# A change to a kernel

A Trainium2 kernel in raw Bass. Each change is traced through the code before it is run; then its result is given, and at the end why.

## The inputs

From the reference program:

~~~python
D_MODEL = 1024
BATCH = 1
SEQ = 2048
DEPTH = 1
ATTN_HEADS = 8
ATTN_KV_HEADS = 2
ATTN_HEAD_DIM = 64
ATTN_GROUP = ATTN_HEADS // ATTN_KV_HEADS
WINDOW = 128
ATTN_BLOCK = 128
ROT_DIM = ATTN_HEAD_DIM // 4
ROPE_THETA = 500000.0
ATTN_Q_WIDTH = ATTN_HEADS * ATTN_HEAD_DIM
ATTN_KV_WIDTH = ATTN_KV_HEADS * ATTN_HEAD_DIM
DN_HEADS = 4
DN_KEY_DIM = 128
DN_VAL_DIM = 128
DN_CONV = 4
DN_CHUNK = 64
DN_K_WIDTH = DN_HEADS * DN_KEY_DIM
DN_V_WIDTH = DN_HEADS * DN_VAL_DIM
DN_CONV_DIM = 2 * DN_K_WIDTH + DN_V_WIDTH
MIX_WIDTH = ATTN_Q_WIDTH + DN_V_WIDTH
FFN_HIDDEN = ((-(-8 * D_MODEL // 3) + 255) // 256) * 256
NORM_EPS = 1e-6
IN_SPLIT_SIZES = (ATTN_Q_WIDTH, ATTN_KV_WIDTH, ATTN_KV_WIDTH, DN_CONV_DIM,
                  DN_HEADS, DN_HEADS, DN_V_WIDTH, D_MODEL, D_MODEL)
IN_WIDTH = sum(IN_SPLIT_SIZES)
kernel_name = "hybrid_swa_sink_gdn_swiglu_adaln"
F32 = jnp.float32
_drawn_inputs = setup_inputs
def setup_inputs(seed: int = 0) -> dict:
    key = jax.random.key(seed)
    ks = jax.random.split(key, 24)
    D = D_MODEL
    def nrm(k, shape, fan_in):
        return jax.random.normal(k, shape, F32) * (fan_in ** -0.5)
    def gain(k, shape):
        return 1.0 + 0.02 * jax.random.normal(k, shape, F32)
    x = jax.random.normal(ks[0], (BATCH, SEQ, D), F32)
    c = jax.random.normal(ks[1], (BATCH, D), F32)
    offset = jax.random.randint(ks[2], (BATCH, 1), 0, 4096, dtype=jnp.int32)
    positions = offset + jnp.arange(SEQ, dtype=jnp.int32)[None, :]
    dt = jnp.exp(jax.random.uniform(ks[13], (DEPTH, DN_HEADS), F32,
                                    jnp.log(0.001), jnp.log(0.1)))
    return {
        "x": x,
        "c": c,
        "positions": positions,
        "ada_w": nrm(ks[3], (DEPTH, D, 6 * D), D),
        "ada_b": 0.01 * jax.random.normal(ks[4], (DEPTH, 6 * D), F32),
        "norm1_g": gain(ks[5], (DEPTH, D)),
        "w_in": nrm(ks[6], (DEPTH, D, IN_WIDTH), D),
        "conv_w": nrm(ks[7], (DEPTH, DN_CONV, 1, DN_CONV_DIM), DN_CONV),
        "q_norm_g": gain(ks[8], (DEPTH, ATTN_HEAD_DIM)),
        "k_norm_g": gain(ks[9], (DEPTH, ATTN_HEAD_DIM)),
        "sinks": 0.5 * jax.random.normal(ks[10], (DEPTH, ATTN_HEADS), F32),
        "a_log": jnp.log(jax.random.uniform(ks[11], (DEPTH, DN_HEADS), F32, 1.0, 16.0)),
        "dt_bias": dt + jnp.log(-jnp.expm1(-dt)),
        "dn_norm_g": gain(ks[12], (DEPTH, DN_VAL_DIM)),
        "w_branch": nrm(ks[14], (DEPTH, MIX_WIDTH, D), ATTN_Q_WIDTH),
        "w_out": nrm(ks[15], (DEPTH, D, D), D),
        "norm2_g": gain(ks[16], (DEPTH, D)),
        "w_gate_up": nrm(ks[17], (DEPTH, D, 2 * FFN_HIDDEN), D),
        "w_down": nrm(ks[18], (DEPTH, FFN_HIDDEN, D), FFN_HIDDEN),
    }
def setup_inputs(seed=0):
    import zlib
    import numpy as np
    out = dict(_drawn_inputs(seed))
    spreads = {}
    factors = {'ada_b': 3.852,
     'norm1_g': 6.297,
     'q_norm_g': 36.043,
     'k_norm_g': 33.046,
     'sinks': 200.0,
     'dn_norm_g': 22.564,
     'norm2_g': 15.323}
    for name, (base, spread) in spreads.items():
        noise = np.random.default_rng([zlib.crc32(name.encode()), seed]).standard_normal(out[name].shape)
        drawn = base * np.exp(spread * noise) if base else spread * noise
        out[name] = __import__('jax').numpy.asarray(drawn.astype(out[name].dtype))
    for name, factor in factors.items():
        out[name] = (out[name] * factor).astype(out[name].dtype)
    return out
~~~

## The kernel

This version passes the check below. Parts that the changes do not touch are left out, as marked.

~~~python
import concourse.bass as bass
from concourse import mybir
import numpy as np
P = 128
D = 1024
SEQ = 2048
HEADS, KV_HEADS, HEAD_DIM = 8, 2, 64
GROUP = HEADS // KV_HEADS
ROT = HEAD_DIM // 4
THETA = 500000.0
DN_HEADS, DN_DIM, TAPS = 4, 128, 4
FFN = 2816
# ... lines 13 to 19 left out
DNT = 3 * DN_HEADS
# ... lines 21 to 34 left out
U_DN = 0
U_AT = U_DN + DNT
U_Z = U_AT + 2 * (ATW // 256)
U_GATE = U_Z + 4
U_BRANCH = U_GATE + 2 * KD
U_OUT = U_BRANCH + KD
U_PER = U_OUT + 8
RING = 3
assert U_PER % RING == 0
UW = 1024
# ... lines 45 to 52 left out
assert J_PER % 4 == 0
# ... lines 54 to 58 left out
def rank_of(which):
    return which - sum(w < which for w in N_OUT.values())
def adds_of(which):
    return KD - 2 if which in N_OUT.values() else KD - 1
def adds_before(which):
    return sum(adds_of(i) for i in range(which))
# ... lines 65 to 68 left out
J_BOTH = J_BA + 2
def sequence():
    units, banks = [], []
    for b in range(NB):
        units += [(U_DN + c, "third bank" if c == 2 else "bank") for c in range(DNT)]
        banks += ["A"] * (2 + DNT + J_BRANCH - J_AT) + ["V"] * (J_PER - J_BRANCH)
        for i in range(3):
            units += [(U_AT + 2 * i, "half"), (U_AT + 2 * i + 1, "two banks")]
        units += [(U_Z + h, "bank") for h in range(DN_HEADS)]
        units += [(U_GATE + i, "bank") for i in range(2 * KD)] + [(U_BRANCH + i, "two banks") for i in range(KD)]
        units += [(U_OUT + i, "bank") for i in range(8)]
    assert len(units) == NB * U_PER and len(banks) == NB * J_PER
    return units, banks
UNITS, BANKS = sequence()
def emptied(b, j, who):
    return BANKS[:b * J_PER + j].count(who)
def last_uses():
    found, j, halves = [], 0, 0
    for _, kind in UNITS:
        if kind == "half":
            halves += 1
            found.append(("half", halves))
        else:
            j += {"bank": 1, "two banks": 2, "third bank": 3}[kind]
# ... lines 93 to 98 stand in the diff
ADA_SUMS = (4, 5, 6, 7, 8, 9, 10, 11)
ADA_BUFFER = (0, 1, 2, 3, 0, 1, 0, 1, 0, 1, 0, 1)
ADA_LANDED = (16, 16, 16, 16, 48, 48, 80, 80, 112, 112, 144, 144)
ADA_BANK = (2, 3, 2, 3, 2, 2, 2, 2, 2, 2, 2, 2)
ADA_ISSUE = {4: (0,), 6: (1,), 18: (2,), 20: (3,)}
def gate_order():
    order = [(i, p) for p in (1, 2) for i in range(2)] + [(2, 1), (2, 2)]
    order += [(1, 5), (0, 5)] + [(i, p) for p in (6, 3, 7, 4) for i in range(2)]
    for i in range(2, NFT):
        order += [(i, 5)] + ([(i, 2)] if i > 2 else []) + [(i, 6), (i, 3), (i, 7)]
        if i + 1 < NFT:
            order.append((i + 1, 1))
        order.append((i, 4))
    return order
GATE_ORDER = gate_order()
GATE_AT = {step: n for n, step in enumerate(GATE_ORDER)}
N_GATE = len(GATE_ORDER)
DOWN_PRODUCTS = (1, 2, 6, 5, 7, 3, 4)
DOWN_ORDER = [(p, kk) for p in DOWN_PRODUCTS for kk in range(NPAIR)]
N_DOWN_STEPS = len(DOWN_ORDER)
N_STEPS = N_GATE + N_DOWN_STEPS
assert N_GATE == 7 * NFT and N_STEPS == 231
SUMMED = [p in (3, 5, 6, 7) for _, p in GATE_ORDER] + [p in (3, 6, 7) for p, _ in DOWN_ORDER]
N_SUMS = sum(SUMMED)
# ... lines 123 to 125 left out
def sums_upto(n):
    return sum(SUMMED[:n + 1])
# ... lines 128 to 142 left out
class Signal:
    def __init__(self, sem, per, before=0):
        self.sem, self.per, self.before = sem, per, before
    def at(self, b, n):
        return b * self.per + (self.before + n)
def layer_program(nc, x, cond, pos, ada_w, ada_bc, g1, g2, qkg, sinks, a_log, dt_bias, conv_w,
# ... lines 149 to 154 left out
    def at(name, shape, dt, offset):
        t = nc.alloc_sbuf_tensor_at(name, shape, dt, offset=offset)
        return t, offset + -(-int(np.prod(shape[1:])) * size[dt] // 32) * 32
# ... lines 158 to 160 left out
    w_raw = [sb(f"w_raw{s}", [P, UW]) for s in range(RING)]
    w_hi = [sb(f"w_hi{s}", [P, UW], fp32r) for s in range(RING)]
    w_lo = [sb(f"w_lo{s}", [P, UW], fp32r) for s in range(RING)]
# ... lines 164 to 199 left out
    raw_last, o = at("raw_last", [P, UW], fp32, place_z)
# ... lines 201 to 256 left out
    assert o <= zone1 + 3 * WQ
# ... lines 258 to 264 left out
    assert o <= zone5 - 2 * KD * BLK * 4
# ... lines 266 to 270 left out
    assert o <= top[0]
    td_raw = [at(f"td_raw{k}", [P, BLK], fp32, start + 2048 * k)[0] for k in range(6)]
    place_hi = start + RING * UW * 4
    place_lo = place_hi + RING * UW * 4
    fw_both, _ = at("fw_both", [P, 2, RING * UW], fp32r, place_hi)
# ... lines 276 to 310 left out
    nea = sb("nea", [P, DN_HEADS])
    al = sb("al", [P, DN_HEADS])
    snk = sb("snk", [P, HEADS])
    TH = [P, NT, DN_HEADS]
    g_e, g_b, g_nb, g_a, g_y, g_l, g_c, g_r, g_g, g_egc, g_dl, g_ed, g_ngc, g_negc, g_br, g_nbr, g_qe = [
        sb(f"g_{n}", TH) for n in ("e", "b", "nb", "a", "y", "l", "c", "r", "g", "egc", "dl", "ed", "ngc", "negc", "br",
                                   "nbr", "qe")]
    gcs = sb("gcs", [P, 2, NT, DN_HEADS])
    a_ss, a_rs = sb("a_ss", [P, HEADS + KV_HEADS]), sb("a_rs", [P, HEADS + KV_HEADS])
    a_mx, a_sm = sb("a_mx", [P, HEADS]), sb("a_sm", [P, HEADS])
    d_ss, d_rt = sb("d_ss", [P, 2 * DN_HEADS]), sb("d_rt", [P, DN_HEADS])
    d_rk = sb("d_rk", [P, DN_HEADS])
    o_ss, o_rs = sb("o_ss", [P, DN_HEADS]), sb("o_rs", [P, DN_HEADS])
    n_ss, n_rs = sb("n_ss", [P, NT]), sb("n_rs", [P, NT])
    d_bias = sb("d_bias", [P, 4])
    w_sa1 = sb("w_sa1", [P, FW])
    w_sa = (w_sa0, w_sa1)
    NPOS = SEQ // P
    pos_i, o = at("pos_i", [P, NPOS], i32, place_pos)
    pos_f, o = at("pos_f", [P, NPOS], fp32, o)
    ang, o = at("ang", [P, NPOS, ROT // 2], fp32, o)
    turn, o = at("turn", [P, NPOS, ROT // 2], fp32, o)
    ang_r, o = at("ang_r", [P, NPOS, ROT // 2], fp32, o)
    park_nt, park_at, park_kd, park_vr, image_t, image_u = [
# ... lines 335 to 340 stand in the diff
    mb = nc.alloc_psum_tensor("mb", [P, 4 * 512], fp32)
    def slot(b, u):
        return (b * U_PER + u) % RING
    def bank(j):
        return gb[:, (j % 4) * 512:(j % 4) * 512 + 512]
    def pair(j):
        return gb[:, (j % 4) * 512:(j % 4) * 512 + 1024].rearrange("p (t n) -> p t n", t=NT)
    def m(i, heads=4):
        return mb[:, i * 512:i * 512 + heads * P].rearrange("p (h n) -> p h n", h=heads)
    def ada_bank(turn):
        return mb[:, ADA_BANK[turn] * 512:ADA_BANK[turn] * 512 + 512]
    def ada_total(turn):
        return ada_sum[:, turn % 3, :]
    def halves(old):
        return mb[:, 0:1024].rearrange("p (b w n) -> p b w n", b=2, w=4)[:, :, 2 * old:2 * old + 2, :]
    def by_parity(ap):
        return ap.rearrange("p (a b) n -> p b a n", b=2)
    def heads_of(t):
        return slice(t * DN_HEADS, (t + 1) * DN_HEADS)
    def base_blocks(ap, n):
        return ap[n * BASE:(n + 1) * BASE, :, n * BASE:(n + 1) * BASE].rearrange("r q c -> q r c")
    def chain(c):
        return m(2) if c < 2 else m(1)
    def block_of(ap, r, c, n):
# ... lines 365 to 369 left out
    def sig(name, per, before=0):
        return Signal(nc.alloc_semaphore(name), per, before)
    w_loaded = [nc.alloc_semaphore(f"w_loaded{s}") for s in range(RING)]
# ... lines 373 to 380 left out
    def gate_raw(b, v):
        return raw_last if v % 4 == 3 else w_raw[(U_PER * (b + 1) + v % 4) % RING]
    def raw_loads(v):
        return 16 * (v // 4 + 1 + (v % 4 == 1))
    def part_slot(b, n):
        r = n + W_AHEAD
        return 2 * ((U_PER * (b + 1) + r // 2 - 1) % RING) + r % 2
# ... lines 388 to 405 left out
    w_high = sig("w_high", U_PER)
    w_ready = sig("w_ready", U_PER, RING)
# ... lines 408 to 413 left out
    n_added, n_stat, n_ms, n_pow, n_spread = [
        nc.alloc_semaphore(f"n_{s}") for s in ("added", "stat", "ms", "pow", "spread")]
# ... lines 416 to 429 left out
    tok_turned, d_sq, d_ssq, d_root, vr_ready, kd_ready, masked, gram, decays, f_ready, q_decayed = [
        sig(s, NT) for s in ("tok_turned", "d_sq", "d_ssq", "d_root", "vr_ready", "kd_ready", "masked", "gram", "decays",
                             "f_ready", "q_decayed")]
    parked = [sig(f"parked{k}", 128) for k in range(2)]
    gathered, imaged_t, imaged_u, first_t, first_u = [
        sig(s, 16 * NBASE) for s in ("gathered", "imaged_t", "imaged_u", "first_t", "first_u")]
    begun, inverted, transposed = sig("begun", 1), sig("inverted", 1), sig("transposed", 1)
    summed = sig("summed", 2 * NT)
    tri_loaded = [sig(f"tri_loaded{k}", 96) for k in range(2)]
    vr_loaded, ak_loaded = sig("vr_loaded", 64), sig("ak_loaded", 128)
    x_prod, x_ready, y_prod, t_merged, ks_prod, r_ready, x2_prod, x2_ready, up_prod, u_merged = [
        sig(s, NT) for s in ("x_prod", "x_ready", "y_prod", "t_merged", "ks_prod", "r_ready", "x2_prod", "x2_ready",
                             "up_prod", "u_merged")]
    z_prod, v_ready, kv_prod, s_ready = (sig("z_prod", NT), sig("v_ready", NT), sig("kv_prod", NT), sig("s_ready", NT, 1))
    o_sq, o_ssq, o_rstd, o_ready, o_turned, dn_saved = [
        sig(s, NT) for s in ("o_sq", "o_ssq", "o_rstd", "o_ready", "o_turned", "dn_saved")]
    oT_high, oT_ready = sig("oT_high", 2), sig("oT_ready", 2)
    gate_open, mg_full, mg_high, mg_ready = [sig(s, KD) for s in ("gate_open", "mg_full", "mg_high", "mg_ready")]
    p_sum, p_high, p_ready, p_used = (sig("p_sum", N_SUMS), sig("p_high", N_STEPS), sig("p_ready", N_STEPS),
                                      sig("p_used", N_STEPS))
    gate_acts, gate_sums = sig("gate_acts", len(ACT_TASKS)), sig("gate_sums", len(SUM_TASKS))
    spill_ready = sig("spill_ready", NPAIR)
    tk_raw, tp_raw, tk_high, tk_ready = sig("tk_raw", 8), sig("tp_raw", 8), sig("tk_high", 20), sig("tk_ready", 20)
    raw_in = [nc.alloc_semaphore(f"raw_in{k}") for k in range(6)]
# ... lines 454 to 463 stand in the diff
        nc.alloc_semaphore(s) for s in ("consts_in", "cond_in", "pool_set", "pos_in", "picks_set", "picks_summed", "w_ba_in")]
    ada_in = [nc.alloc_semaphore(f"ada_in{k}") for k in range(4)]
    c_silu, ada_rows, ada_kept, ada_done, ada_prod, ada_read, ang_done, sin_done, nea_exp = [
        nc.alloc_semaphore(s) for s in ("c_silu", "ada_rows", "ada_kept", "ada_done", "ada_prod", "ada_read", "ang_done",
                                        "sin_done", "nea_exp")]
    zeroed = nc.alloc_semaphore("zeroed")
    ada_half = [nc.alloc_semaphore(f"ada_half{k}") for k in range(4)]
    x_half = nc.alloc_semaphore("x_half")
    alone = nc.alloc_semaphore("alone")
    N_CONSTS, N_COND = 6, 4
    wq_first = [Signal(ada_half[k], 16, 16) for k in range(3)]
    wq_in = {1: Signal(ada_half[3], 48, 16), 2: Signal(x_half, 48, 16), 3: Signal(pos_in, 48, 16)}
    xd_in = [Signal(ada_in[k], 16, (144, 144, 16, 16)[k]) for k in range(4)]
# ... lines 477 to 484 stand in the diff
        eng.wait_ge(signal.sem, value)
        eng.sem_inc(alone, 1)
    x_t = x.rearrange("b k p n -> b p k n")
    out_t = out.rearrange("b k p n -> b p k n")
    with nc.Block() as block:
        @block.sync
        def _(sp):
            first_half, last_half = slice(0, 4), slice(4, 8)
            def load_piece(turn):
                k = ADA_BUFFER[turn]
                sp.dma_start(ada_buf[k][:, first_half, :], ada_w[ADA_PIECE[turn]][:, first_half, :]
                             ).then_inc(ada_half[turn] if turn < ADA_FIRST else ada_in[k], 16)
                sp.dma_start(ada_buf[k][:, last_half, :], ada_w[ADA_PIECE[turn]][:, last_half, :]).then_inc(ada_in[k], 16)
            def load_unit_at_once(u):
                sp.dma_start(w_raw[u][:, :], wstream[u]).then_inc(w_loaded[u], 16)
            load_piece(0)
            for s in (w_ready, full, half_done, silu_done, stored, s_ready):
                sp.sem_inc(s.sem, s.before)
            sp.dma_start(xs[:, first_half, :], x_t[0, :, first_half, :]).then_inc(x_half, 16)
            sp.dma_start(xs[:, last_half, :], x_t[0, :, last_half, :]).then_inc(x_loaded, 16)
            load_piece(1)
            load_unit_at_once(0)
            load_unit_at_once(1)
            load_piece(2)
            load_piece(3)
# ... lines 510 to 517 stand in the diff
                if former and former[-1] in ADA_ROWS:
                    sp.wait_ge(ada_rows, ADA_ROWS.index(former[-1]) + 1)
                elif former:
                    sp.wait_ge(ada_done, ADA_SUMS.index(former[-1]) + 1)
                if turn in (8, 9):
                    sp.wait_ge(v_evac, emptied(0, J_OUT, "V"))
                load_piece(turn)
            for dst, src in ((gains, qkg), (taps, conv_w), (dng, dn_g)):
                sp.dma_start(dst[:], src).then_inc(consts_in, 16)
            for dst, src in ((snk, sinks), (al, a_log), (dtb, dt_bias)):
                sp.dma_start(dst[:, :], src.to_broadcast([P, src.shape[1]])).then_inc(consts_in, 16)
            def clear_images():
                sp.wait_ge(pool_set, 1)
                for t in range(NT):
                    for image in (image_t, image_u):
                        sp.dma_start(image[:, heads_of(t), :], state[:, :, :]).then_inc(zeroed, 16)
            def park(b, t):
                sp.wait_ge(f_ready.sem, f_ready.at(b, t + 1))
                for kept, staged in ((park_nt, st_nt), (park_at, st_at), (park_kd, st_kd), (park_vr, st_vr)):
                    sp.dma_start(kept[:, heads_of(t), :], staged[t % 2][:, :, :]).then_inc(parked[t % 2].sem, 16)
            def gather(b):
                for k in range(2):
                    sp.wait_ge(parked[k].sem, parked[k].at(b, 128))
                for n in range(NBASE):
                    sp.dma_start(nt_c[n * NC:(n + 1) * NC, :, :], base_blocks(park_nt, n)).then_inc(gathered.sem, 16)
# ... lines 543 to 573 left out
            for b in range(NB):
                for u in range(U_PER):
# ... lines 576 to 600 left out
                    if u == U_OUT + 5:
# ... lines 602 to 616 left out
                        clear_images()
                    if b == 2 and u < RING:
                        sp.wait_ge(t_ready.sem, t_ready.at(0, (73, 75, 77)[u]))
                    if b or u >= RING:
                        load_unit(b, u)
                if b % 2 == 0:
                    continue
                be = b // 2
                def load_raw(v, tile=None):
                    sp.dma_start(gate_raw(b, v)[:, :], wgate[v if tile is None else tile]).then_inc(f_loaded[v % 4].sem, 16)
                def store_hidden(q):
                    sp.wait_ge(spill_ready.sem, spill_ready.at(be, q + 1))
                    sp.dma_start(park_t[be][q], spill[:, 0:7, :]).then_inc(spilled.sem, 16)
                def load_parts(n):
                    k = part_slot(b, n)
                    if n < PARTS:
                        sp.wait_ge(full.sem, full.at(b, J_OUT + (6, 7, 7, 8, 8, 6)[n]))
                    else:
                        sp.wait_ge(p_used.sem, p_used.at(be, n - PARTS + 1))
                    if n == 0:
                        for done in range(PARTS):
                            sp.wait_ge(parts_out[done].sem, parts_out[done].at(0, 16 * len(uses[done])))
                    sp.dma_start(fw_both[:, :, k * FW:k * FW + FW].bitcast(fp32), park_w[n]).then_inc(parts_in[k].sem, 16)
                if be == 0:
# ... lines 641 to 647 stand in the diff
                                sp.wait_ge(p_ready.sem, p_ready.at(be, GATE_AT[i - 2, 4 if v % 2 else 7] + 1))
                            load_raw(v, 4 if v == 1 else v)
                        if i == 1:
                            sp.wait_ge(p_ready.sem, p_ready.at(be, GATE_AT[2, 2] + 1))
                            load_raw(1)
                        if i % 2 and i >= 3:
                            q = i // 2 - 1
                            sp.wait_ge(spill_ready.sem, spill_ready.at(be, q + 1))
                            sp.dma_start(park_t[be][q], spill[:, 0:7, :]).then_inc(spilled.sem, 16)
                if be:
                    for n in range(N_GATE):
                        load_parts(n)
                        for q in range(NPAIR - 1):
                            if n == GATE_AT[2 * q + 1, 4] + 8:
                                store_hidden(q)
                    for k in range(PARTS):
                        sp.wait_ge(parts_in[k].sem, parts_in[k].at(0, 16 * len(uses[k])))
                pieces = (slice(0, 2), slice(2, 6), slice(6, NPAIR))
                def load_down(q, k):
                    sp.dma_start(wq[q][:, pieces[k], :], wdown[q][:, pieces[k], :]).then_inc(
                        wq_in[q].sem if q else wq_first[k].sem, 16)
                def load_hidden(step):
                    p, kk = DOWN_ORDER[step]
                    place = HIDDEN_AT[p]
                    k = raw_slot(step)
                    sp.dma_start(td_raw[k][:, :], park_t[be][kk, :, place, :]).then_inc(t_loaded[k].sem, 16)
# ... lines 674 to 715 left out
        def _(pool):
# ... lines 717 to 746 left out
            for b in range(NB):
# ... lines 748 to 776 left out
                def first_sums(b):
                    be = b // 2
                    if be == 0:
                        for v in (0, 2):
                            pool.wait_ge(f_loaded[v].sem, f_loaded[v].at(be, 16))
# ... lines 782 to 807 left out
                for c in (2, 3):
                    out_power(c)
                norm_power(N_NEXT[b])
                if b % 2:
                    norm_power(N_OUT[b])
                    first_sums(b)
                if b == 1:
                    norm_power(N_DOWN)
        @block.scalar
        def _(act):
            act.dma_start(cs[:], cond).then_inc(cond_in, 16)
            act.dma_start(cbias[:], ada_bc).then_inc(cond_in, 16)
            act.dma_start(nrm_g[:, 0, :], g1).then_inc(cond_in, 16)
            act.dma_start(nrm_g[:, 1, :], g2).then_inc(cond_in, 16)
            act.dma_start(pos_i[:, :], pos).then_inc(pos_in, 16)
            act.wait_ge(cond_in, 16 * N_COND)
            act.activation(cs[:, :], cs[:, :], ACT.Silu).then_inc(c_silu, 1)
            def unit_used(b, u):
                g = b * U_PER + u
                if g >= 0:
                    which, n = LAST_USE[g]
                    signal = full if which == "full" else half_done
                    act.wait_ge(signal.sem, signal.at(0, n))
            def split(b, u):
# ... lines 832 to 842 stand in the diff
                if which == N_OPEN and k > 4:
                    act.wait_ge(n_added, k - 4)
                if which and k > 2:
                    act.wait_ge(n_added, adds_before(which) + k - 2)
                act.activation(square_of(which, k), x_tile, ACT.Square).then_inc(n_sq.sem, 1)
            def norm_high(which, k):
                mod, source = (1, xs[:, k, :]) if which in (2, 6) else (0, nf[:, k % 2, :])
                act.wait_ge(n_scaled.sem, n_scaled.at(which, k + 1))
                act.activation(h_hi[:, k, :], source, ACT.Identity, bias=mod_b[:, mod, k:k + 1]).then_inc(n_high.sem, 1)
            def park_tiles(b, c):
                part = slice(2 * c, 2 * c + 2)
                act.wait_ge(x1_out.sem, x1_out.at(b, 2 * c + 2))
                act.dma_start(park_x[b][:, part, :], x1[:, part, :]).then_inc(stored.sem, 16)
            def high(b, n):
                be, r = b // 2, n + W_AHEAD
                if be and n < N_GATE:
                    return
                if not be and PARTS <= n < N_GATE + PARTS:
                    done = parts_out[part_slot(b, n - PARTS)]
                    act.wait_ge(done.sem, done.at(0, parts_count(n - PARTS)))
                if n < PARTS:
                    act.wait_ge(full.sem, full.at(b, J_OUT + (6, 7, 7, 8, 8, 6)[n]))
                else:
                    act.wait_ge(p_used.sem, p_used.at(be, n - PARTS + 1))
                if n < N_GATE:
                    i, p = GATE_ORDER[n]
                    if (i, p) == (2, 1):
                        act.wait_ge(f_loaded[1].sem, f_loaded[1].at(be, 16))
                    elif p in (1, 4):
                        v = 2 * i + (p == 4)
                        act.wait_ge(f_loaded[v % 4].sem, f_loaded[v % 4].at(be, raw_loads(v)))
# ... lines 874 to 887 left out
            def token_high(b, step):
                be, k = b // 2, raw_slot(step)
                act.wait_ge(t_loaded[k].sem, t_loaded[k].at(be, 16 * (step // 6 + 1)))
# ... lines 891 to 934 left out
            act.wait_ge(picks_summed, 1)
            act.activation(rows_of[:, :, :], of_tile[0:GCK, 0, :].unsqueeze(2).to_broadcast([GCK, NT, P]), ACT.Copy
                           ).then_inc(picks_set, 1)
            def keep_rows(turn):
                act.wait_ge(ada_rows, ADA_ROWS.index(turn) + 1)
                if turn == 3:
                    act.wait_ge(ada_prod, 1)
                act.activation(ada_total(turn), ada_bank(turn), ACT.Copy).then_inc(ada_kept, 1)
# ... lines 943 to 949 left out
            act.activation(sinb[:, :, :], ang_r[:, :, :], ACT.Sin).then_inc(sin_done, 1)
            act.activation(cosb[:, :, :], ang[:, :, :], ACT.Sin).then_inc(sin_done, 1)
# ... lines 952 to 964 left out
            def constants():
                act.wait_ge(consts_in, 16 * N_CONSTS)
                act.activation(nea[:, :], al[:, :], ACT.Exp).then_inc(nea_exp, 1)
# ... lines 968 to 970 left out
            for b in range(NB):
# ... lines 972 to 1038 left out
                split(b, U_AT + 2)
                features(0)
                split(b, U_AT + 3)
                token_out(0)
                split(b, U_AT + 4)
                key_decays(0)
                features(1)
                split(b, U_AT + 5)
# ... lines 1047 to 1193 left out
                split(b, U_OUT + 2)
                for i in range(8):
# ... lines 1196 to 1200 left out
                    if i < 5 or (b % 2 == 0 and i < 7):
                        split(b, U_OUT + i + 3)
# ... lines 1203 to 1275 left out
        def _(dve):
# ... lines 1277 to 1281 left out
            MAGIC = float(1.5 * 2 ** 23)
            def modulation(turn):
                v, half = divmod(ADA_PIECE[turn], 2)
                dve.wait_ge(ada_prod, turn + 1)
                dst = (mod_b, mod_a, mod_g)[v % 3][:, v // 3, half * 4:half * 4 + 4]
                dve.tensor_tensor(dst, ada_bank(turn)[:, 0:4], cbias[:, v, half * 4:half * 4 + 4], ALU.add).then_inc(ada_read, 1)
                if v % 3 == 1:
                    dve.drain()
                    dve.tensor_scalar(dst, dst, 1.0, None, ALU.add)
                    dve.drain()
                    dve.tensor_tensor(dst, dst, nrm_g[:, v // 3, half * 4:half * 4 + 4], ALU.mult)
                    dve.drain()
            def ada_sums(turn):
                buf, total = ada_buf[ADA_BUFFER[turn]], ada_total(turn)
                dve.wait_ge(ada_in[ADA_BUFFER[turn]], ADA_LANDED[turn])
                dve.wait_ge(ada_prod, turn)
                for k in range(KD):
                    if k == 0:
                        last = dve.tensor_scalar(total, buf[:, k, :], cs[:, 0:1], None, ALU.mult)
                    else:
                        dve.drain()
                        last = dve.scalar_tensor_tensor(total, buf[:, k, :], cs[:, k:k + 1], total, ALU.mult, ALU.add)
                last.then_inc(ada_done, 1)
            def split(b, u):
# ... lines 1306 to 1312 stand in the diff
                dve.wait_ge(n_sq.sem, n_sq.at(which, k + 1))
                dve.drain()
                total = square_of(which, 0)
                dve.tensor_tensor(total, total, square_of(which, k), ALU.add).then_inc(n_added, 1)
            def norm_mean(which):
                dve.wait_ge(n_stat, which + 1)
                dve.tensor_scalar(n_ss[:, :], mb[:, 0:NT], 1.0 / D, EPS, ALU.mult, ALU.add).then_inc(n_ms, 1)
            def norm_scale(which, k, x_tile):
                mod = 1 if which in (2, 3, 6, 7) else 0
                scaled = x_tile if mod else nf[:, k % 2, :]
                if k == 0:
                    dve.wait_ge(n_spread, which + 1)
                dve.drain()
                dve.scalar_tensor_tensor(scaled, root_of(which), mod_a[:, mod, k:k + 1], x_tile,
                                         ALU.mult, ALU.mult).then_inc(n_scaled.sem, 1)
            def norm_low(which, k):
                mod, source = (1, xs[:, k, :]) if which in (2, 6) else (0, nf[:, k % 2, :])
                dve.wait_ge(n_high.sem, n_high.at(rank_of(which), k + 1))
                dve.scalar_tensor_tensor(h_lo[:, k, :], source, mod_b[:, mod, k:k + 1], h_hi[:, k, :].bitcast(fp32),
                                         ALU.add, ALU.subtract).then_inc(n_ready.sem, 1)
            dve.wait_ge(pool_set, 1)
            dve.memset(g_wide[:, :], 0.0)
            dve.tensor_reduce(gather8[:, :], ident[:, :].rearrange("p (q c) -> p c q", c=32)[:, 0:2 * DN_HEADS, :], AX.X, ALU.add)
            dve.tensor_reduce(of_head[:, :], ident[:, :].rearrange("p (q h) -> p h q", h=DN_HEADS), AX.X, ALU.add)
# ... lines 1337 to 1339 left out
            dve.tensor_tensor(of_tile[:, 0, :], of_tile[:, 0, :], of_tile[:, 1, :], ALU.add).then_inc(picks_summed, 1)
            dve.wait_ge(cond_in, 16 * N_COND)
            dve.wait_ge(c_silu, 1)
# ... lines 1343 to 1397 left out
            def scales():
                dve.wait_ge(consts_in, 16 * N_CONSTS)
                dve.wait_ge(nea_exp, 1)
                dve.tensor_scalar(nea[:, :], nea[:, :], -1.0, None, ALU.mult)
                dve.tensor_scalar(gains[:, 0, :], gains[:, 0, :], HEAD_DIM ** -0.5, None, ALU.mult)
                dve.wait_ge(sin_done, 2)
# ... lines 1404 to 1411 left out
            def weight_sum(b, n):
# ... lines 1413 to 1419 left out
                if n < N_GATE:
                    i, p = GATE_ORDER[n]
                    gate, up = gate_raw(b, 2 * i), gate_raw(b, 2 * i + 1)
                    if p == 5:
                        v = 2 * i + 1
                        dve.wait_ge(f_loaded[v % 4].sem, f_loaded[v % 4].at(be, raw_loads(v)))
                        last = dve.tensor_tensor(out, up[:, 0:FW], up[:, FW:], ALU.add)
                    elif p == 6:
                        if i == 2:
                            dve.wait_ge(f_loaded[0].sem, f_loaded[0].at(be, raw_loads(4)))
# ... lines 1430 to 1554 left out
            for b in range(NB):
# ... lines 1556 to 1662 left out
                split(b, U_AT + 2)
# ... lines 1664 to 1668 left out
                for t in range(NT):
                    split(b, U_AT + 2 * t + 3)
                    split(b, U_AT + 2 * t + 4)
# ... lines 1672 to 1862 left out
                split(b, U_OUT + 2)
                dve.wait_ge(x1_loaded.sem, x1_loaded.at(b, 16))
                for i in range(KD):
# ... lines 1866 to 1876 left out
                    if i < 5 or (b % 2 == 0 and i < 7):
                        split(b, U_OUT + i + 3)
# ... lines 1879 to 1975 left out
        def _(pe):
            pe.wait_ge(pool_set, 1)
            def ada_product(turn):
                if turn in ADA_ROWS:
                    pe.wait_ge(ada_kept, ADA_ROWS.index(turn) + 1)
# ... lines 1981 to 1990 left out
            def ada_row_sums(turn, some=range(KD)):
# ... lines 1992 to 2001 left out
                if KD - 1 in some:
                    last.then_inc(ada_rows, 1)
# ... lines 2004 to 2017 left out
            def keep_warm(j, count):
                for _ in range(count):
                    pe.matmul(bank(j)[:, 0:P], ident[:, :], ident[:, :], start=True, stop=True)
            def norm_spread(which):
                pe.wait_ge(n_pow, which + 1)
                for t in range(NT):
                    last = pe.matmul(root_of(which)[:, t * P:t * P + P], n_rs[:, t:t + 1].to_broadcast([P, P]), ident[:, :],
                                     start=True, stop=True)
                last.then_inc(n_spread, 1)
            keep_warm(3, 14)
            pe.wait_ge(c_silu, 1)
            ada_row_sums(0)
            keep_warm(3, 4)
            ada_product(0)
            keep_warm(3, 21)
            ada_row_sums(1, range(4))
            norm_stat(N_OPEN)
            ada_row_sums(1, range(4, KD))
            norm_spread(N_OPEN)
            ada_product(1)
            keep_warm(3, 8)
            def free_bank(b, j):
                g = b * J_PER + j - 4
                if b == 2 and j < 4:
# ... lines 2042 to 2052 stand in the diff
                    w = (w_lo if part == 2 else w_hi)[s][:, k * P:k * P + P]
                    r = (lo if part == 1 else hi)[:, k, :]
                    last = pe.matmul(bank(j), w, r, start=(i == 0), stop=(i == n - 1))
                return last
            def by_group(b, j, hi, lo):
                pe.wait_ge(w_ba_in, 16)
                free_bank(b, j)
                for part in (hi, lo):
                    for k in range(KD):
                        rows = slice(32 * (k % GROUPS), 32 * (k % GROUPS) + 32)
                        last = pe.matmul(bank(j)[rows, :], w_ba[:, k, :], part[:, k, :].bitcast(fp32),
                                         start=(part is hi and k < GROUPS), stop=(part is lo and k >= GROUPS))
# ... lines 2065 to 2071 stand in the diff
                for t in range(NT):
                    if t == 2 and between is not None:
                        between()
                    for k in range(kn):
                        for part in range(3):
                            l = (lo if part == 1 else hi)[:, half * kn + k, t * P:t * P + P]
                            w = (w_lo if part == 2 else w_hi)[s][:, k * 256:k * 256 + 256]
                            first = half == 0 and k == 0 and part == 0 and t % 2 == 0
                            final = half == 1 and k == kn - 1 and part == 2
                            last = pe.matmul(pair(j)[:, t, :], l, w, start=first, stop=final, skip_group_check=True)
                return last
            def turn_qk(b, t):
                pe.wait_ge(qk_ready.sem, qk_ready.at(b, t + 1))
                for h in range(4):
                    pe.transpose(m(0)[:, h, :], qk[:, h * P:h * P + P], ident[:, :])
                pe.transpose(m(1)[:, 0, :], qk[:, HEADS * HEAD_DIM:QKW], ident[:, :]).then_inc(qk_turned.sem, 1)
            def product(out, k, tile, hi, lo, c, first, last):
                for part in range(3):
                    w = (fw_lo if part == 2 else fw_hi)[k][:, c * P:c * P + P]
                    done = pe.matmul(out, w, (lo if part == 1 else hi)[:, tile, :] if tile is not None else (lo if part == 1 else hi),
                                     start=(first and part == 0), stop=(last and part == 2), skip_group_check=True)
                return done
            def gate_bank_free(b, i, p):
                be = b // 2
# ... lines 2096 to 2109 left out
            def gate_product(b, n, k):
                i, p = GATE_ORDER[n]
                if k == 0:
                    if b // 2:
                        landed = parts_in[part_slot(b, n)]
# ... lines 2115 to 2130 left out
            for b in range(NB):
# ... lines 2132 to 2185 left out
                def turn_features(t):
                    if t == 0:
                        pe.wait_ge(silu_done.sem, silu_done.at(b, 8))
                        pe.wait_ge(g_all.sem, g_all.at(b, 1))
                        pe.wait_ge(picks_set, 1)
# ... lines 2191 to 2217 left out
                token_half(U_AT, J_AT, 0)
                for t in range(NT):
                    u, j = U_AT + 2 * t, J_AT + 2 * t
# ... lines 2221 to 2381 left out
                fill(7)
                level_x2(2)
                fill(6)
                level_u(2)
                turn_delta(1)
                fill(5)
                level_x(3)
                solve(2)
                fill(4)
                level_y(3)
                fill(6)
                delta_products(2)
                level_x2(3)
                fill(7)
                level_u(3)
                fill(5)
                keys_state(3)
                fill(8)
                solve(3)
                turn_delta(2)
                fill(12)
                delta_products(3)
                fill(16 * 24)
                turn_delta(3)
# ... lines 2406 to 2412 stand in the diff
                    s = slot(b, u)
                    for k in range(4):
                        for part in range(3):
                            kk = 4 * side + k
                            w = (w_lo if part == 2 else w_hi)[s][:, kk * P:kk * P + P]
                            side_hi, side_lo = ((oA_hi, oA_lo), (oD_hi, oD_lo))[side]
                            r = (side_lo if part == 1 else side_hi)[:, k, :]
                            last = pe.matmul(bank(j), w, r, start=(k == 0 and part == 0), stop=(k == 3 and part == 2))
                    if side:
                        last.then_inc(full.sem, 2)
                branch(0, 0)
                branch(1, 0)
                branch(0, 1)
                branch(1, 1)
                for i in range(2, KD):
                    branch(i, 0)
                    branch(i, 1)
                def merged_ready(k):
                    pe.wait_ge(mg_ready.sem, mg_ready.at(b, k + 1))
                feature_pair(U_OUT, J_OUT, mg_hi, mg_lo, range(KD), merged_ready)
                norm_stat(N_NEXT[b])
                for i in range(2, KD):
                    if i == 3:
                        norm_spread(N_NEXT[b])
                    feature_unit(U_OUT + i, J_OUT + i, mg_hi, mg_lo)
# ... lines 2438 to 2490 left out
def kernel(x, c, positions, ada_w, ada_b, norm1_g, w_in, conv_w, q_norm_g, k_norm_g, sinks, a_log, dt_bias,
# ... lines 2492 to 2500 left out
    def feature(w, n0):
        return w[:, n0:n0 + P].reshape(KD, P, P).transpose(1, 0, 2).reshape(P, UW)
# ... lines 2503 to 2511 left out
    assert len(units) == U_PER
# ... lines 2513 to 2536 left out
    for name, a in ins.items():
        a = arr(a)
        arrays[f"in_{name}"] = a
        args.append(nc.dram_tensor(f"in_{name}", a.shape, mybir.dt.from_np(a.dtype), kind="ExternalInput").ap())
    args.append(nc.dram_tensor("out_0", (NB, KD, P, BLK), mybir.dt.float32, kind="ExternalOutput").ap())
# ... lines 2542 to 2544 left out
~~~

## The check

Each version is built for the chip and then run in the instruction-level simulator with its race detector on. The run must end, and the outputs must be finite and agree with the reference within bounds. A version can fail by a data race, a semaphore race, a deadlock, NaN or inf, wrong values, a read of memory that it has not written, or a refusal by the build. The simulator fills memory that was never written with NaN and refuses most reads of bytes that still belong to an earlier tile.

## Change 1, to the kernel above

~~~diff
--- before.py
+++ after.py
@@ -93,6 +93,12 @@
             found.append(("full", j))
     return found, halves // NB
 LAST_USE, HALVES = last_uses()
+def is_kept(g):
+    return g >= U_PER and g % U_PER >= U_AT
+def splits_to(g):
+    return sum(not is_kept(i) for i in range(g + 1))
+KEPT_PER_SLOT = (U_PER - U_AT) // RING
+assert U_AT % RING == 0
 ADA_FIRST, ADA_TURNS = 4, 12
 ADA_PIECE = (2, 0, 3, 1) + tuple(range(4, 12))
 ADA_ROWS = (0, 1, 2, 3)
@@ -335,6 +341,7 @@
         nc.dram_tensor(f"scratch_{n}", (P, NC, P), fp32, kind="Internal").ap()
         for n in ("nt", "at", "kd", "vr", "t", "u")]
     park_x = [nc.dram_tensor(f"scratch_x{b}", (P, KD, BLK), fp32, kind="Internal").ap() for b in range(NB)]
+    park_u = nc.dram_tensor("scratch_units", (U_PER - U_AT, P, 2, UW), fp32, kind="Internal").ap()
     park_w = nc.dram_tensor("scratch_parts", (N_GATE, P, 2, FW), fp32, kind="Internal").ap()
     park_t = [nc.dram_tensor(f"scratch_hid{k}", (NPAIR, P, 7, BLK), fp32, kind="Internal").ap() for k in range(NB // 2)]
     gb = nc.alloc_psum_tensor("gb", [P, 4 * 512], fp32)
@@ -454,10 +461,17 @@
     slots = [sum(raw_slot(step) == k for step in range(N_DOWN_STEPS)) for k in range(6)]
     gate_loads = [16 * (2 * NFT // 4 + (k == 1)) if k < 4 else 0 for k in range(6)]
     uses = [[n for n in range(N_GATE) if part_slot(1, n) == k] for k in range(PARTS)]
-    per_raw = [16 * (slots[k] + len(uses[k])) for k in range(6)]
-    f_loaded = [Signal(raw_in[k], per_raw[k]) for k in range(4)]
-    t_loaded = [Signal(raw_in[k], per_raw[k], gate_loads[k]) for k in range(6)]
-    parts_in = [Signal(raw_in[k], 0, gate_loads[k] + 16 * slots[k]) for k in range(6)]
+    unit_in = [KEPT_PER_SLOT * 32 if k >= 4 else 0 for k in range(6)]
+    per_raw = [16 * (slots[k] + len(uses[k])) + 2 * unit_in[k] for k in range(6)]
+    f_loaded = [Signal(raw_in[k], per_raw[k], unit_in[k]) for k in range(4)]
+    t_loaded = [Signal(raw_in[k], per_raw[k], unit_in[k] + gate_loads[k]) for k in range(6)]
+    parts_in = [Signal(raw_in[k], 0, 3 * unit_in[k] + gate_loads[k] + 16 * slots[k]) for k in range(6)]
+    def kept_landed(b, u):
+        k = (5, 4, None)[slot(b, u)]
+        n = (b - 1) * KEPT_PER_SLOT * 32 + 32 * ((u - U_AT) // RING + 1)
+        if k is None:
+            return sin_done, 1 + n
+        return raw_in[k], n + (gate_loads[k] + 16 * slots[k] if b >= 2 else 0)
     t_high, t_ready = sig("t_high", N_DOWN_STEPS), sig("t_ready", N_DOWN_STEPS)
     d_evac, d_last = sig("d_evac", 28), sig("d_last", 3)
     consts_in, cond_in, pool_set, pos_in, picks_set, picks_summed, w_ba_in = [
@@ -477,8 +491,12 @@
     out_stored = [Signal(w_ba_in, 32, 16), Signal(cond_in, 32, 16 * N_COND), Signal(consts_in, 32, 16 * N_CONSTS),
                   sig("out_last", 32)]
     spilled = Signal(zeroed, 16 * NPAIR, 16 * 2 * NT)
+    unit_out = [Signal(sem, 0, 1) for sem in (c_silu, picks_set, picks_summed)]
     parts_out = [Signal(sem, 0, before) for sem, before in (
-        (c_silu, 1), (ada_kept, len(ADA_ROWS)), (nea_exp, 1), (picks_set, 1), (picks_summed, 1), (ada_rows, len(ADA_ROWS)))]
+        (c_silu, 1 + KEPT_PER_SLOT * 32), (ada_kept, len(ADA_ROWS)), (nea_exp, 1), (picks_set, 1 + KEPT_PER_SLOT * 32),
+        (picks_summed, 1 + KEPT_PER_SLOT * 32), (ada_rows, len(ADA_ROWS)))]
+    def store_landed(u):
+        return unit_out[u % RING].sem, unit_out[u % RING].at(0, 32 * ((u - U_AT) // RING + 1))
     def parts_count(n):
         return 16 * (uses[part_slot(1, n)].index(n) + 1)
     def wait_alone(eng, signal, value):
@@ -510,8 +528,11 @@
             load_unit_at_once(2)
             sp.dma_start(w_ba[:, :, :], w_ba_cols).then_inc(w_ba_in, 16)
             def load_unit(b, u):
-                sp.wait_ge(w_ready.sem, b * U_PER + (u + 1))
-                s = slot(b, u)
+                g, s = b * U_PER + u, slot(b, u)
+                if is_kept(g):
+                    return
+                former = [i for i in range(s, g, RING) if not is_kept(i)][-1]
+                sp.wait_ge(w_ready.sem, w_ready.at(0, splits_to(former)))
                 sp.dma_start(w_raw[s][:, :], wstream[UNITS[b * U_PER + u][0]]).then_inc(w_loaded[s], 16)
             def load_later(turn):
                 former = [t for t in range(turn) if ADA_BUFFER[t] == ADA_BUFFER[turn]]
@@ -641,7 +662,7 @@
                     for i in range(NFT):
                         for v in (2 * i, 2 * i + 1):
                             if v < 3:
-                                sp.wait_ge(w_ready.sem, w_ready.at(b, U_OUT + 6 + v))
+                                sp.wait_ge(w_ready.sem, w_ready.at(0, splits_to(b * U_PER + U_AT - RING + v)))
                             elif v == 3:
                                 sp.wait_ge(dn_saved.sem, dn_saved.at(b, NT))
                             else:
@@ -832,11 +853,27 @@
                 s = slot(b, u)
                 if b * U_PER + u >= NB * U_PER:
                     return
-                act.wait_ge(w_loaded[s], 16 * ((b * U_PER + u) // RING + 1))
                 unit_used(b, u - RING)
+                if is_kept(b * U_PER + u):
+                    if b == 1 and u == U_AT:
+                        for last in range(U_PER - RING, U_PER):
+                            act.wait_ge(*store_landed(last))
+                    act.dma_start(w_hi[s][:, :].bitcast(fp32), park_u[u - U_AT][:, 0, :]).then_inc(kept_landed(b, u)[0], 16)
+                    act.dma_start(w_lo[s][:, :].bitcast(fp32), park_u[u - U_AT][:, 1, :]).then_inc(kept_landed(b, u)[0], 16)
+                    return
+                act.wait_ge(w_loaded[s], 16 * (sum(not is_kept(i) for i in range(s, b * U_PER + u + 1, RING))))
                 if b == 2 and u < RING:
                     act.wait_ge(p_used.sem, p_used.at(0, (229, 231, 227)[u]))
+                if U_AT <= b * U_PER + u - RING < U_PER:
+                    act.wait_ge(*store_landed(b * U_PER + u - RING))
                 act.activation(w_hi[s][:, :], w_raw[s][:, :], ACT.Copy).then_inc(w_high.sem, 1)
+                if U_AT + 2 <= b * U_PER + u < U_PER + 2:
+                    store_unit(b * U_PER + u - 2)
+            def store_unit(g):
+                s = g % RING
+                act.wait_ge(w_ready.sem, w_ready.at(0, splits_to(g)))
+                act.dma_start(park_u[g - U_AT][:, 0, :], w_hi[s][:, :].bitcast(fp32)).then_inc(unit_out[s].sem, 16)
+                act.dma_start(park_u[g - U_AT][:, 1, :], w_lo[s][:, :].bitcast(fp32)).then_inc(unit_out[s].sem, 16)
             def norm_squares(which, k, x_tile):
                 if k == 0 and which:
                     act.wait_ge(n_stat, which)
@@ -1306,7 +1343,10 @@
                 s = slot(b, u)
                 if b * U_PER + u >= NB * U_PER:
                     return
-                dve.wait_ge(w_high.sem, b * U_PER + (u + 1))
+                g = b * U_PER + u
+                if is_kept(g):
+                    return
+                dve.wait_ge(w_high.sem, w_high.at(0, splits_to(g)))
                 dve.tensor_tensor(w_lo[s][:, :], w_raw[s][:, :], w_hi[s][:, :].bitcast(fp32), ALU.subtract
                                   ).then_inc(w_ready.sem, 1)
             def norm_add(which, k):
@@ -2042,11 +2082,17 @@
                     pe.wait_ge(d_evac.sem, d_evac.at(0, 25 + j))
                 elif g >= 0:
                     pe.wait_ge(a_evac if BANKS[g] == "A" else v_evac, emptied(0, g + 1, BANKS[g]))
+            def parts_there(b, u):
+                g = b * U_PER + u
+                if is_kept(g):
+                    pe.wait_ge(*kept_landed(b, u))
+                else:
+                    pe.wait_ge(w_ready.sem, w_ready.at(0, splits_to(g)))
             def by_feature(b, u, j, hi, lo, kk=range(KD), first=0, count=None):
                 s, n = slot(b, u), 3 * len(kk)
                 count = n if count is None else count
                 if first == 0:
-                    pe.wait_ge(w_ready.sem, w_ready.at(b, u + 1))
+                    parts_there(b, u)
                     free_bank(b, j)
                 for i in range(first, first + count):
                     k, part = kk[i // 3], i % 3
@@ -2065,7 +2111,7 @@
                 return last
             def by_token(b, u, j, half, hi, lo, kn=4, between=None):
                 s = slot(b, u)
-                pe.wait_ge(w_ready.sem, w_ready.at(b, u + 1))
+                parts_there(b, u)
                 if half == 0:
                     free_bank(b, j)
                     free_bank(b, j + 1)
@@ -2406,7 +2452,7 @@
                 def branch(i, side):
                     u, j = U_BRANCH + i, J_BRANCH + 2 * i + side
                     if side == 0:
-                        pe.wait_ge(w_ready.sem, w_ready.at(b, u + 1))
+                        parts_there(b, u)
                     if i == 0:
                         pe.wait_ge(oT_ready.sem, oT_ready.at(b, side + 1))
                     free_bank(b, j)
~~~

### Trace

1. The diff, hunk by hunk.
- `is_kept`, `splits_to`, `KEPT_PER_SLOT`, and an assert on `U_AT`.
- DRAM `park_u`, (U_PER - U_AT, P, 2, UW).
- `unit_in`, new bases for `f_loaded`, `t_loaded`, `parts_in` on `raw_in[k]`, and `kept_landed` on `raw_in[5]`, `raw_in[4]`, `sin_done`.
- `unit_out` on `c_silu`, `picks_set`, `picks_summed`, shifted `parts_out`, and `store_landed`.
- `load_unit` skips kept units and waits on the former real split.
- The gate loads with v < 3 wait on another `w_ready` count.
- The ACT `split` loads kept units by DMA into `w_hi`/`w_lo`, and `store_unit` saves those of block 0.
- The DVE `split` skips kept units.
- PE gets `parts_there` in `by_feature`, `by_token` and `branch`.

2. Sizes. DNT = 12, so U_AT = 12. The three pairs of the AT loop give U_Z = 18, then U_GATE = 22, U_BRANCH = 38, U_OUT = 46, U_PER = 54. Both 12 and 54 divide by 3. KEPT_PER_SLOT = 42/3 = 14, so 448 increments per slot and block. The code's use of b == 2 and be 0/1 fits four blocks.

3. Is `w_raw` reused too early? For g = 15 in block 0 the former unit is 12, `splits_to(12)` = 13, and the base of 3 makes 16, which equals the old g + 1. For g = 54 the former is 51, threshold 55, the old value again. For g = 108 the former is 63: `is_kept` is false because 63 % 54 = 9. For g = 162 it is 117. `w_loaded` counts only non-kept units of the slot, matching the DMAs issued. Gate loads v = 0, 1, 2 wait for `1*54+12-3+v` = 63, 64, 65, the last real splits in slots 0, 1, 2, and `gate_raw` picks slot (108+v) % 3 = v. These agree.

4. Stores in block 0. ACT `split(14)` activates slot 2, then calls `store_unit(12)`, which waits for w_ready 3+13 before reading `w_hi[0]`, `w_lo[0]`. That wait covers DVE's write of `w_lo` and, through `w_high`, ACT's write of `w_hi`. Could `split(15)` overwrite slot 0 during the store? `act.wait_ge(*store_landed(...))` for g-3 = 12 asks for c_silu 1 + 32, and the base of c_silu is one Silu increment. At the end, split 54 stores 52 and split 55 stores 53; g = 54, 55, 56 wait for stores 51, 52, 53. Two DMAs share a semaphore, yet the threshold is their full 32 and no third is in flight there. The slot is safe.

5. Do the stores upset earlier uses of those semaphores? The waits `c_silu, 1`, `picks_set, 1` and `picks_summed, 1` are met by the one engine increment, which precedes the stores. `parts_out` starts at 1 + 448 for those three; the totals are 14*32 = 448. Units 51 to 53 are waited for before the first kept load in block 1, which also orders the DRAM reads of `park_u` behind all its writes.

6. Can `store_unit` deadlock? ACT at split(g) needs DVE's split(g-2). At the printed places ACT 14, 15, 16, 17 need DVE 12, 13, 14, 15; DVE has 15 and 16 at t = 0. In the output loop both streams call `U_OUT + i + 3`, so a gap of two units remains. Part of both streams is left out; the printed part has no cycle.

7. Kept loads overwrite `w_hi`/`w_lo`. `unit_used(b, u - RING)` stands first, so PE has finished with the old unit; PE itself waited for that unit's parts, so the former writes are ordered as well. Operands: fp32 DRAM [P, 1024] against bitcast fp32 SBUF, HWDGE without a cast. DMA to SBUF is legal.

8. `raw_in[4]` over time: block 1 kept 448, then hidden loads 16*slots[4] (`t_loaded` base 448), block 2 and 3 kept (`kept_landed` adds 16*slots for b >= 2: starts 448+16*slots and 896+16*slots), then `parts_in` base 3*448+16*slots. For be = 1 `t_loaded` is at 16*(slots+uses)+896+448. All sums match, and gate_loads[4] is 0. `raw_in[5]` is the same. `raw_in[0..3]` has unit_in 0, unchanged.

9. Parts loads of block 3 on `raw_in[4]`/`[5]`: the waits (6,7,7,8,8,6) fit slots 0, 1, 1, 2, 2, 0, so W_AHEAD would be 3, and k = 4, 5 belong to n = 3, 4, after J_OUT + 8. All kept loads have landed by then.

10. Slot 2 on `sin_done`. `kept_landed` returns `sin_done, 1 + n`. Who increments it? `act.activation(sinb...).then_inc(sin_done, 1)` and `act.activation(cosb...).then_inc(sin_done, 1)`: two, and DVE waits `sin_done, 2`. So the base is 2. For b = 1, u = 14, n = 32 and the threshold is 33, while both DMAs finished give 34. With u = 17: 65 against 66. Last, b = 3, u = 53: 2*448 + 448 + 1 = 1345 against 1346. Every slot 2 wait is one short.

11. What does one short mean? The Trainium skill's DMA page says a DMA's semaphore counts up to 16 engines that finish independently, and only the full 16 means that all data landed. At 33, one of the 32 engine completions may be missing: eight partitions of `w_lo[2]` for a 128-partition transfer. PE then reads them through `parts_there(1, 14)` with no other wait between. Does another line close it? `free_bank` concerns PSUM only, and `unit_used` orders the load behind the old reader, not the new one. No printed line closes it.

12. Could it stay invisible? If the simulator adds each DMA's 16 at once, the values are 2, 18, 34; 33 is reached only at 34 and both DMAs are ordered. If increments land one by one, or the detector demands the full count, the matmul and the DMA write are unordered. The Trainium skill does not say which the simulator does.

13. DVE: kept units return before the `w_high` wait, and ACT returns before the activation, so both counts stay equal to `splits_to`.

14. Weighing. All other counts agree. The one fault is the `sin_done` base of 1 where two increments came before. It is real on the chip; in the check it depends on how finely DMA increments are modelled. The forecast is a data race on `w_hi[2]`/`w_lo[2]` at unit 14 of block 1, between the kept load and PE's matmul, with a substantial chance that increments of 16 hide it.

Verdict before the run: it fails with a data race (chance of passing: 42 in 100).

### Result

The version failed with a semaphore race.

~~~text
SemaphoreRace: PE (I-15912) waits for semaphore $246 sin_done >= 33, which can be met part-way through Activation (I-2792) (incremented it to 18), Activation (I-2793) (incremented it to 34): on hardware the wait may pass before all of it has landed.
~~~

## Trying a fix

Steps 10 and 11 found this. After the two Sin increments, the first slot 2 load's DMAs, I-2792 and I-2793, take sin_done to 18 and 34, so the 33 from `return sin_done, 1 + n` is one short. The base must be 2.

~~~diff
--- before.py
+++ after.py
@@ -471,5 +471,5 @@
         n = (b - 1) * KEPT_PER_SLOT * 32 + 32 * ((u - U_AT) // RING + 1)
         if k is None:
-            return sin_done, 1 + n
+            return sin_done, 2 + n
         return raw_in[k], n + (gate_loads[k] + 16 * slots[k] if b >= 2 else 0)
     t_high, t_ready = sig("t_high", N_DOWN_STEPS), sig("t_ready", N_DOWN_STEPS)
~~~

Every slot 2 wait now asks for both whole DMAs: 34 for unit 14 of block 1, 66 for unit 17, and 1346 for the last, which equals 2 + 3*448, so none is unreachable. The raw_in bases and the three store counts were recounted and agree. The remaining risk is a fault later than block 1's unit 14, such as the earlier gate loads or a left-out use of these semaphores. Chance of passing: 88 in 100.

The patched version passed the check.

The pass confirms that a base of 2 lets each slot 2 threshold end on a whole load, and that no second fault was hidden behind it in the simulator; the patched version was not run on a chip. The patch cures the fault. It adds no wait, gives up none of the kept loads, and its one line serves slot 2 in blocks 1, 2 and 3, so no other place needs mending.

## Why change 1 failed

The Trainium skill's DMA page decides the case: only the full count of a DMA means that all its data has landed. Before the change PE waited on `w_ready`, which the Vector engine raised by 1 after writing `w_lo[s]`, and `sin_done` carried no DMA completions. On a chip the matmul could read part of `w_lo[2]` stale; this was not run.

The trace in hindsight. Steps 10 and 11 reached the cause. Step 12 left open whether whole increments of 16 would hide the short wait. The message shows whole totals and still refuses the wait, so the check judges the threshold against the increments and not only against the order of the run.

Steps 12 and 14 then weighed "a data race" on `w_hi[2]`/`w_lo[2]` and a substantial chance of a pass, although what step 10 had found was a wait that can be met part-way through a DMA's completion count. That is the semaphore race in the check's list of failures. The printed `kept_landed`, the two `.then_inc(sin_done, 1)` and the two loads of 16 were enough to choose it, and to rate passing far lower than 42. The counts recounted in steps 3 and 8 hold.

To carry over. When DMA completions are put on a semaphore that earlier instructions already raised, count every earlier increment and check that each threshold that waits for a DMA includes all of its 16. Any other DMA on that semaphore must be counted whole as well, or be ordered after the wait or after the increments that the wait counts. A threshold that can be met part-way through a DMA's 16 is a semaphore race, even if the simulated order looks safe.
